# A change to a kernel

A Trainium2 kernel in raw Bass. Each change is traced through the code before it is run; then its result is given, and at the end why.

## The inputs

From the reference program:

~~~python
D_MODEL = 1024
BATCH = 1
SEQ = 512
DEPTH = 1
HEAD_DIM = 64
D_MIX = D_MODEL
N_FOX = (3 * D_MIX // 8) // HEAD_DIM
N_MOBA = (3 * D_MIX // 8) // HEAD_DIM
D_FOX = N_FOX * HEAD_DIM
D_MOBA = N_MOBA * HEAD_DIM
D_LRU = D_MIX - D_FOX - D_MOBA
LRU_GROUP = HEAD_DIM
N_LRU_GROUPS = D_LRU // LRU_GROUP
N_OUT_HEADS = D_MIX // HEAD_DIM
Q_BLOCK = 128
MOBA_BLOCK = 256
MOBA_TOPK = 3
MOBA_Q_CHUNK = 64
CONV_WIDTH = 4
LRU_C = 8.0
D_FF = -(-8 * D_MODEL // (3 * 256)) * 256
ALPHA = (2 * DEPTH) ** 0.25
BETA = (8 * DEPTH) ** -0.25
LN_EPS = 1e-5
RMS_EPS = 1e-6
NEG = -1e30
IN_SIZES = [D_FOX, D_FOX, D_FOX, N_FOX,
            D_MOBA, D_MOBA, D_MOBA,
            D_LRU, D_LRU]
N_IN = sum(IN_SIZES)
IN_SPLITS = [int(s) for s in np.cumsum(IN_SIZES)[:-1]]
kernel_name = "hymba_fox_moba_rglru_deepnorm"
~~~

The reference program's inputs, by name, type and shape:

~~~text
x: float32 [1, 512, 1024]
w_in: float32 [1, 1024, 2822]
b_fgate: float32 [1, 6]
conv_w: float32 [1, 4, 256]
conv_b: float32 [1, 256]
w_rgate: float32 [1, 4, 64, 64]
b_rgate: float32 [1, 256]
w_igate: float32 [1, 4, 64, 64]
b_igate: float32 [1, 256]
lru_lambda: float32 [1, 256]
out_norm_g: float32 [1, 1024]
w_out: float32 [1, 1024, 1024]
ln1_g: float32 [1, 1024]
ln1_b: float32 [1, 1024]
w_ffn_gate: float32 [1, 1024, 2816]
w_ffn_up: float32 [1, 1024, 2816]
w_ffn_down: float32 [1, 2816, 1024]
ln2_g: float32 [1, 1024]
ln2_b: float32 [1, 1024]
~~~

## The kernel

This version passes the check below. Parts that the changes do not touch are left out, as marked.

~~~python
import math
from contextlib import ExitStack
import concourse.bass as bass
from concourse import mybir
def hymba_layer(nc, x, w_in, b_fgate, conv_w, conv_b, w_rgate, b_rgate, w_igate, b_igate, lru_lambda,
                out_norm_g, w_out, ln1_g, ln1_b, w_ffn_gate, w_ffn_up, w_ffn_down, ln2_g, ln2_b, out):
    F32 = mybir.dt.float32
    F32R = mybir.dt.float32r
    ALU = mybir.AluOpType
    ACT = mybir.ActivationFunctionType
    P = 128
    _, S, D = x.shape
    DC = D // P
    ST = S // P
    NFOX = b_fgate.shape[1]
    DH = w_rgate.shape[2]
    DLRU = conv_b.shape[1]
    DFOX = NFOX * DH
    DMOBA = D - DLRU - DFOX
    F = w_ffn_gate.shape[2]
    FT = F // P
    CW = conv_w.shape[1]
    H2 = S
    PAIRS = (DFOX + DMOBA) // P
    FOXP = DFOX // P
    MOBAP = DMOBA // P
    LT = DLRU // P
    YT = D // P
    ALPHA = 2 ** 0.25
    SCALE = 1.0 / math.sqrt(DH)
    BIG = 1e30
    LRU_C = 8.0
    LN_EPS = 1e-5
    RMS_EPS = 1e-6
    BN = 512
    C_FQ, C_FK, C_FV, C_FF = 0, DFOX, 2 * DFOX, 3 * DFOX
    C_MQ = C_FF + NFOX
    C_MK = C_MQ + DMOBA
    C_MV = C_MK + DMOBA
    C_LX = C_MV + DMOBA
    C_LG = C_LX + DLRU
    U_FF = 2 * LT
    U_QKV = U_FF + 1
    U_OUT = U_QKV + 3 * PAIRS
    U_FFN = U_OUT + YT
    U_DOWN = U_FFN + 2 * FT
    SLOTS = 4
# ... lines 48 to 54 left out
    NORMS = YT
# ... lines 56 to 59 left out
    def sb(stack, name, shape, dt=F32):
        return stack.enter_context(nc.sbuf_tensor(name, shape, dt))
    def sem(name):
        return ctx.enter_context(nc.semaphore(name))
# ... lines 64 to 111 left out
    PT_STRIDE = S - P
    PT_COLS = (ST - 1) * PT_STRIDE + S
# ... lines 114 to 119 left out
    ffn = ExitStack()
    hid = sb(ffn, "hid", [P, FT * S])
    h_hi = sb(ffn, "h_hi", [P, SLOTS, S], F32R)
    h_lo = sb(ffn, "h_lo", [P, SLOTS, S], F32R)
# ... lines 124 to 127 left out
    def fg(k):
        return gb[0:NFOX, k // 2, k % 2 * S:(k % 2 + 1) * S] if k < 4 else yn[0:NFOX, YT + 3 - k, :]
    psum = ctx.enter_context(nc.psum_tensor("psum", [P, 8, H2], F32))
    B_SCORE, B_TRANS, B_OUT = 2, 4, 6
# ... lines 132 to 213 left out
    def f32(ap):
        return ap.bitcast(F32)
    def unit(u):
        return u % SLOTS
    def score_no(p, i, h):
        return (p * ST + i) * 2 + h + 1
    def by_key(buf, h, i):
        row = buf[:, h, i * P:(i + 1) * P]
        return bass.AP(row.tensor, row.offset, [row.ap[0], [PT_STRIDE, i + 1], [1, P]])
    def blocks(bank, n):
        return psum[:, bank, 0:n * P].rearrange("p (j c) -> p j c", c=P)
    mean_squares = psum[:, B_OUT + 1, 0:2 * ST]
    def x1_blocks(s, b):
        return psum[:, 2 * s + b, :].rearrange("p (c n) -> p c n", n=P)
    def heads(part):
        return vv[:, :, :, part * DH:(part + 1) * DH]
    def v_blocks():
        return psum[:, B_TRANS, :].rearrange("p (t h c) -> p t h c", t=ST, h=2)
    def wait_y(eng, n):
        if n < LT:
            eng.wait_ge(lru_done, n + 1)
        else:
            eng.wait_ge(half_added, 2 * (n - LT) + 2)
    R_CONV, R_CONVB, R_BR = 0, CW * LT, (CW + 1) * LT
    R_BI, R_LAM, R_G = R_BR + LT, R_BR + 2 * LT, R_BR + 3 * LT
    NPAR = R_G + YT
    PAR_DMAS = 7
    DOWN_TURNS = (FT - 6) // 4
    ATANH = [1.0 / (2 * n + 1) for n in range(1, 9)]
    block = ctx.enter_context(nc.Block())
    @block.sync
    def _(sp):
        def load(u, dst, src):
            if u >= SLOTS:
                sp.wait_ge(w_lo_done, u - SLOTS + 1)
            sp.dma_start(dst, src).then_inc(raw_in[unit(u)], 16)
        def by_chunk(u):
            return raw[:, unit(u), :].rearrange("p (c n) -> p c n", c=DC)
        W = D // ST
# ... lines 253 to 261 left out
        for n, m in enumerate(out_tiles):
            load(U_OUT + n, raw[:, unit(U_OUT + n), :], w_out[0, m * P:(m + 1) * P, :])
        with sp.Fori(0, FT // 2) as it:
            for k in range(4):
                u = U_FFN + k
# ... lines 267 to 269 left out
        for i, v in enumerate((ln2_g, ln2_b)):
            sp.wait_ge(x1_done, 2 * ST)
            sp.dma_start(gb[:, i, :], v[0].partition_broadcast(P)).then_inc(gb_in, 16)
        for f in range(FT):
            load(U_DOWN + f, raw[:, unit(U_DOWN + f), :], w_ffn_down[0, f * P:(f + 1) * P, :])
        for s in range(ST):
            for b in range(2 if s < ST - 1 else 1):
                cols = slice(b * BN, (b + 1) * BN)
                sp.wait_ge(out_ready, 2 * s + b + 1)
# ... lines 279 to 284 left out
        def settle(ins):
            steps[0] += 1
            ins.then_inc(pool_step, 1)
            pool.wait_ge(pool_step, steps[0])
# ... lines 289 to 317 left out
        def add_times(dst, a, c, b):
            settle(nc.gpsimd.tensor_scalar(fg(0), a, c, None, ALU.add))
            settle(nc.gpsimd.tensor_tensor(dst, fg(0), b, ALU.mult))
# ... lines 321 to 372 left out
    def _(act):
# ... lines 374 to 381 left out
        def split_w(u, turn=0):
            act.wait_ge(raw_in[unit(u)], turn * 16 + 16 * (u // SLOTS + 1))
            if u >= SLOTS:
                act.wait_ge(unit_used, turn * 4 + (u - SLOTS + 1))
            nc.scalar.activation(w_hi[:, unit(u), :], raw[:, unit(u), :], ACT.Copy).then_inc(w_hi_done, 1)
# ... lines 387 to 413 left out
        nc.scalar.activation(fg(0), psum[0:NFOX, U_FF % 2, :], ACT.Abs, bias=bf[:, 0:1]).then_inc(logexp_done, 1)
        act.wait_ge(logexp_done, 3)
        nc.scalar.activation(fg(1), fg(0), ACT.Exp, scale=-1.0).then_inc(logexp_done, 1)
        split_w(U_QKV + 2)
        act.wait_ge(log_decay_done, 2)
        act.wait_ge(gates_done, LT)
        for t in range(LT):
            nc.scalar.activation(a_t[:, t, :], ri[:, 0, t, :], ACT.Exp, scale=lam[:, 6, t:t + 1]).then_inc(decay_done, 1)
            nc.scalar.activation(th[:, t, :], ri[:, 0, t, :], ACT.Tanh, scale=lam[:, 7, t:t + 1]).then_inc(decay_done, 1)
        def q_high(p, u):
            act.wait_ge(unit_used, u + 1)
            nc.scalar.activation(q_hi[:, p % 2, :], psum[:, u % 2, :], ACT.Copy, scale=-SCALE).then_inc(q_hi_done, 1)
        def k_high(p, u):
            act.wait_ge(unit_used, u + 1)
            nc.scalar.activation(k_hi[:, p % 2, :], psum[:, u % 2, :], ACT.Copy).then_inc(k_hi_done, 1)
        def v_copy(p, u):
            act.wait_ge(unit_used, u + 1)
            if p >= 1:
                act.wait_ge(v_tr, p)
            nc.scalar.activation(vT[:, :], psum[:, u % 2, :], ACT.Copy).then_inc(vT_done, 1)
        def square(n):
            wait_y(act, n)
            if n >= 1:
                act.wait_ge(ms_mm, n)
            nc.scalar.activation(sq[:, :], yraw[:, n % 2, :], ACT.Square).then_inc(sq_done, 1)
        def rms(n):
            act.wait_ge(ms_mm, n + 1)
            if n >= 1:
                act.wait_ge(rstd_spread, n)
            nc.scalar.activation(log_ms[:, :], mean_squares, ACT.Ln, bias=eps[:, 0:1]).then_inc(ms_read, 1)
            act.wait_ge(ms_read, n + 1)
            nc.scalar.activation(rstd[:, :, :], log_ms[:, :].unsqueeze(2).to_broadcast([P, ST * 2, DH]), ACT.Exp,
                                 scale=-0.5).then_inc(rstd_done, 1)
        def rstd_rows(n, s):
            k = n * ST + s
            act.wait_ge(var_done, k + 1)
            r = rstd_ln[:, s % 2:s % 2 + 1]
            nc.scalar.activation(r, mv[:, s % 2, 1:2], ACT.Ln, bias=eps[:, 1:2]).then_inc(var_log, 1)
            act.wait_ge(var_log, k + 1)
            nc.scalar.activation(r, r, ACT.Exp, scale=-0.5).then_inc(rstd_ln_done, 1)
        def y_high(n):
            act.wait_ge(yn_done, n + 1)
            act.wait_ge(unit_used, U_OUT)
            nc.scalar.activation(a_hi[:, n, :], yn[:, n, :], ACT.Copy).then_inc(y_hi_done, 1)
        def exponentials(p, i):
            for h in range(2):
                n = score_no(p, i, h)
                act.wait_ge(masked, n)
                if n > 4:
                    act.wait_ge(p_tr, n - 4)
                nc.scalar.activation(prob[:, i % 2, h, 0:(i + 1) * P], smask[:, h, 0:(i + 1) * P], ACT.Exp, scale=-1.0,
                                     bias=nmax[:, h:h + 1], accum_out=rsum[:, h:h + 1]).then_inc(exps, 1)
        def transposed_hi(p, i):
            for h in range(2):
                act.wait_ge(p_tr, score_no(p, i, h))
                if i == 0 and p >= 1:
                    act.wait_ge(pv_done, 2 * (p - 1) + h + 1)
                nc.scalar.activation(by_key(pt_hi, h, i), blocks(B_TRANS + h, i + 1), ACT.Copy).then_inc(pt_hi_done, 1)
        def attend(p, u):
            more = p + 1 < PAIRS
            if not more:
                y_high(0)
            act.wait_ge(v_tr, p + 1)
            if p >= 1:
                act.wait_ge(pv_done, 2 * p)
            nc.scalar.activation(heads(0), v_blocks(), ACT.Copy).then_inc(v_hi_done, 1)
            exponentials(p, 0)
            if more:
                if p >= 1:
                    values_out(p - 1)
                split_w(u + 2)
                exponentials(p, 1)
            else:
                y_high(1)
                split_w(u + 2)
                exponentials(p, 1)
                values_out(p - 1)
            transposed_hi(p, 0)
            if p == 0:
                square(0)
                act.wait_ge(consts_made, 1)
                rms(0)
            square(p + 1)
            if more:
                q_high(p + 1, u)
            else:
                y_high(2)
            exponentials(p, 2)
            transposed_hi(p, 1)
            rms(p + 1)
            split_w(u + 3)
            exponentials(p, 3)
            transposed_hi(p, 2)
            if more:
                k_high(p + 1, u + 1)
                split_w(u + 4)
            else:
                y_high(3)
            transposed_hi(p, 3)
            if more:
                v_copy(p + 1, u + 2)
        def values_out(p):
            for h in range(2):
                act.wait_ge(pv_done, 2 * p + h + 1)
                if 2 * p + h >= 1:
                    act.wait_ge(half_added, 2 * p + h)
                nc.scalar.activation(otmp[:, :], psum[DH:P, B_OUT + h, :], ACT.Copy).then_inc(o_copied, 1)
        q_high(0, U_QKV)
        act.wait_ge(root_arg, 1)
        nc.scalar.activation(th[:, :, :], th[:, :, :], ACT.Sqrt).then_inc(root_done, 1)
        split_w(U_QKV + 3)
        nc.scalar.preload_act_table_set("natural_log_exp_and_others")
        k_high(0, U_QKV + 1)
        split_w(U_QKV + 4)
        v_copy(0, U_QKV + 2)
        for p in range(PAIRS):
            attend(p, U_QKV + 3 * (p + 1))
        values_out(PAIRS - 1)
        for n in range(LT + 2, NORMS - 1):
            y_high(n)
        square(NORMS - 1)
        rms(NORMS - 1)
        y_high(NORMS - 1)
        for n in range(SLOTS, YT):
            split_w(U_OUT + n)
        def x1_high(s):
            for b in range(2):
                act.wait_ge(x1_tr, 2 * s + b + 1)
                nc.scalar.activation(a_hi[:, 4 * b:4 * b + 4, s * P:(s + 1) * P], x1_blocks(s, b), ACT.Copy)\
                  .then_inc(x1_hi_done, 1)
        rstd_rows(0, 0)
        for s in range(1, ST - 1):
            rstd_rows(0, s)
            x1_high(s - 1)
        split_w(U_FFN)
        split_w(U_FFN + 1)
        x1_high(ST - 2)
        rstd_rows(0, ST - 1)
        x1_high(ST - 1)
        def ffn_turn(it):
            for f in range(2):
                for k in range(2):
                    split_w(U_FFN + 2 + 2 * f + k, it)
                act.wait_ge(unit_used, it * 4 + (U_FFN + 2 * f + 1))
                if it is not first:
                    act.wait_ge(hid_done, it * 2 + (f - 1))
                nc.scalar.activation(silu[:, f, :], psum[:, 2 * f, :], ACT.Silu).then_inc(silu_done, 1)
        first = 0
        ffn_turn(first)
        with act.Fori(1, FT // 2) as it:
            ffn_turn(it)
        def split_h(f, turn=0):
            if f >= SLOTS:
                act.wait_ge(unit_used, turn * 4 + (U_DOWN + f - SLOTS + 1))
            act.wait_ge(hid_done, turn * 4 + (f + 1))
            nc.scalar.activation(h_hi[:, f % SLOTS, :], hid[:, bass.ds(turn * (4 * S) + f * S, S)], ACT.Copy)\
              .then_inc(h_hi_done, 1)
        split_h(0)
        split_h(1)
        for f in range(2, 4):
            split_w(U_DOWN + f)
            split_h(f)
        with act.Fori(0, DOWN_TURNS) as it:
            for f in range(4, 8):
                split_w(U_DOWN + f, it)
                split_h(f, it)
        for f in range(FT - 2, FT):
            split_w(U_DOWN + f)
            split_h(f)
        nc.scalar.preload_act_table_set("natural_log_exp_and_others")
        for s in range(ST):
            rstd_rows(1, s)
        act.wait_ge(out_ready, 2 * ST)
        act.dma_start(out_v[:, ST - 1, BN:], z[:, (ST - 1) % 2, BN:]).then_inc(out_stored[(ST - 1) % 2], 16)
    @block.vector
    def _(dve):
        steps = [0]
        def step(ins):
            steps[0] += 1
            ins.then_inc(dve_step, 1)
            return steps[0]
        def settled(n=None):
            dve.wait_ge(dve_step, n or steps[0])
        def split_w(u, turn=0):
            dve.wait_ge(w_hi_done, turn * 4 + (u + 1))
            nc.vector.tensor_tensor(w_lo[:, unit(u), :], raw[:, unit(u), :], f32(w_hi[:, unit(u), :]), ALU.subtract)\
              .then_inc(w_lo_done, 1)
        def log_sigmoid(t):
            step(nc.vector.tensor_scalar(t(3), t(1), 2.0, None, ALU.add))
            settled()
            step(nc.vector.reciprocal(t(4), t(3)))
            settled()
            step(nc.vector.tensor_tensor(t(3), t(1), t(4), ALU.mult))
            settled()
            step(nc.vector.tensor_tensor(t(4), t(3), t(3), ALU.mult))
            settled()
            step(nc.vector.tensor_scalar(t(5), t(4), ATANH[-1], None, ALU.mult))
            for c in reversed(ATANH[:-1]):
                settled()
                step(nc.vector.scalar_tensor_tensor(t(5), t(5), c, t(4), ALU.add, ALU.mult))
            settled()
            step(nc.vector.scalar_tensor_tensor(t(5), t(5), 1.0, t(3), ALU.add, ALU.mult))
            settled()
            step(nc.vector.scalar_tensor_tensor(t(0), t(5), -2.0, t(2), ALU.mult, ALU.add))
            settled()
        def q_low(p, u):
            dve.wait_ge(q_hi_done, p + 1)
            nc.vector.scalar_tensor_tensor(q_lo[:, p % 2, :], psum[:, u % 2, :], -SCALE, f32(q_hi[:, p % 2, :]),
                                           ALU.mult, ALU.subtract).then_inc(q_lo_done, 1)
        def k_low(p, u):
            dve.wait_ge(k_hi_done, p + 1)
            nc.vector.tensor_tensor(k_lo[:, p % 2, :], psum[:, u % 2, :], f32(k_hi[:, p % 2, :]), ALU.subtract)\
              .then_inc(k_lo_done, 1)
        for c in range(DC):
            if c == 2:
                split_w(0)
            dve.wait_ge(x_hi_done, c + 1)
            nc.vector.tensor_tensor(a_lo[:, c, :], psum[:, 2 + c % 6, :], f32(a_hi[:, c, :]), ALU.subtract)\
              .then_inc(x_lo_done, 1)
        split_w(1)
        dve.wait_ge(par_tr, 1)
        nc.vector.tensor_copy(par[:, 0:NPAR], psum[:, 7, 0:NPAR]).then_inc(par_done, 1)
        dve.wait_ge(par_done, 1)
        for t in range(LT):
            split_w(t + 2)
            dve.wait_ge(xb_done, t + 1)
            dve.wait_ge(pad_made, 1)
            def tap(j):
                n = R_CONV + j * LT + t
                return xb[:, t, j:j + S], par[:, n:n + 1]
            src, w = tap(CW - 1)
            step(nc.vector.tensor_scalar(xc[:, t, :], src, w, par[:, R_CONVB + t:R_CONVB + t + 1], ALU.mult, ALU.add))
            for j in reversed(range(CW - 1)):
                src, w = tap(j)
                settled()
                ins = nc.vector.scalar_tensor_tensor(xc[:, t, :], src, w, xc[:, t, :], ALU.mult, ALU.add)
# ... lines 650 to 652 left out
        split_w(LT + 2)
        split_w(LT + 3)
        split_w(LT + 4)
        dve.wait_ge(logexp_done, 2)
        step(nc.vector.tensor_scalar(lam[:, 2, :], par[:, R_LAM:R_LAM + LT], 0.0, None, ALU.min))
        log_sigmoid(lambda k: lam[:, k, :])
        for k, sign in ((6, 1.0), (7, -1.0)):
            nc.vector.tensor_scalar(lam[:, k, :], lam[:, 0, :], sign * LRU_C, None, ALU.mult).then_inc(log_decay_done, 1)
        dve.wait_ge(logexp_done, 4)
        nc.vector.tensor_scalar(fg(2), psum[0:NFOX, U_FF % 2, :], bf[:, 0:1], 0.0, ALU.add, ALU.min)\
          .then_inc(ff_read, 1)
        split_w(U_QKV + 2)
        q_low(0, U_QKV)
        dve.wait_ge(decay_done, 2 * LT)
        dve.wait_ge(gates_done, 2 * LT)
        sq_a = xb[:, :, 0:S]
        step(nc.vector.tensor_tensor(sq_a, a_t[:, :, :], a_t[:, :, :], ALU.mult))
        settled()
        step(nc.vector.scalar_tensor_tensor(th[:, :, :], sq_a, 1.0, th[:, :, :], ALU.add, ALU.mult))
        settled()
        nc.vector.tensor_scalar(th[:, :, :], th[:, :, :], 1e-32, None, ALU.max).then_inc(root_arg, 1)
        split_w(U_QKV + 3)
        step(nc.vector.tensor_tensor(xc[:, :, :], ri[:, 1, :, :], xc[:, :, :], ALU.mult))
        settled()
        k_low(0, U_QKV + 1)
        dve.wait_ge(root_done, 1)
        step(nc.vector.tensor_tensor(th[:, :, :], th[:, :, :], xc[:, :, :], ALU.mult))
        settled()
        for t in range(LT):
            step(nc.vector.tensor_tensor_scan(xb[:, t, 0:S], a_t[:, t, :], th[:, t, :], 0.0, ALU.mult, ALU.add))
        dve.wait_ge(gelu_done, LT)
        settled()
        for t in range(LT):
            nc.vector.tensor_tensor(yraw[:, t, :], xb[:, t, 0:S], lg[:, t, :], ALU.mult).then_inc(lru_done, 1)
        def norm(n):
            dve.wait_ge(rstd_spread, n + 1)
            g = R_G + y_tile[n]
            nc.vector.scalar_tensor_tensor(yn[:, n, :], yraw[:, n % 2, :], par[:, g:g + 1],
                                           psum[:, B_OUT, :], ALU.mult, ALU.mult).then_inc(yn_done, 1)
        def y_low(n):
            dve.wait_ge(y_hi_done, n + 1)
            nc.vector.tensor_tensor(a_lo[:, n, :], yn[:, n, :], f32(a_hi[:, n, :]), ALU.subtract).then_inc(y_lo_done, 1)
        def mask_scores(p, i):
            w = (i + 1) * P
            for h in range(2):
                n = score_no(p, i, h)
                dve.wait_ge(scores, n)
                if n > 2:
                    dve.wait_ge(exps, n - 2)
                nc.vector.tensor_tensor_reduce(out=smask[:, h, 0:w], in0=psum[:, B_SCORE + h, 0:w], in1=mask[:, S - w:S],
                                               scale=1.0, scalar=BIG, op0=ALU.add, op1=ALU.min,
                                               accum_out=nmax[:, h:h + 1]).then_inc(masked, 1)
        def normalise(p, i):
            for h in range(2):
                dve.wait_ge(exps, score_no(p, i, h))
                step(nc.vector.reciprocal(rinv[:, h:h + 1], rsum[:, h:h + 1]))
            for h in range(2):
                settled()
                row = prob[:, i % 2, h, 0:(i + 1) * P]
                nc.vector.tensor_scalar(row, row, rinv[:, h:h + 1], None, ALU.mult).then_inc(probs, 1)
        def transposed_lo(p, i):
            for h in range(2):
                dve.wait_ge(pt_hi_done, score_no(p, i, h))
                nc.vector.tensor_tensor(by_key(pt_lo, h, i), blocks(B_TRANS + h, i + 1), f32(by_key(pt_hi, h, i)),
                                        ALU.subtract).then_inc(pt_lo_done, 1)
        def attend(p, u):
            more = p + 1 < PAIRS
            if not more:
                y_low(0)
            mask_scores(p, 0)
            dve.wait_ge(v_hi_done, p + 1)
            nc.vector.tensor_tensor(heads(1), v_blocks(), f32(heads(0)), ALU.subtract).then_inc(v_lo_done, 1)
            normalise(p, 0)
            if not more:
                y_low(1)
            mask_scores(p, 1)
            if p >= 1 and more:
                values_sum(p - 1)
            split_w(u + 2)
            normalise(p, 1)
            if not more:
                values_sum(p - 1)
            transposed_lo(p, 0)
            if p == MOBAP - 1:
                dve.wait_ge(forget_log, 1)
                nc.vector.tensor_tensor_scan(fg(1), f32(fox_g[0:NFOX, :]), fg(0), 0.0, ALU.mult, ALU.add)\
                  .then_inc(forget_sum, 1)
            mask_scores(p, 2)
            if p == 0:
                norm(0)
            if more:
                q_low(p + 1, u)
            else:
                y_low(2)
            transposed_lo(p, 1)
            normalise(p, 2)
            mask_scores(p, 3)
            split_w(u + 3)
            normalise(p, 3)
            transposed_lo(p, 2)
            norm(p + 1)
            if more:
                k_low(p + 1, u + 1)
                split_w(u + 4)
            else:
                y_low(3)
            transposed_lo(p, 3)
        def values_sum(p):
            for h in range(2):
                dve.wait_ge(o_copied, 2 * p + h + 1)
                nc.vector.tensor_tensor(yraw[h * DH:(h + 1) * DH, (p + LT) % 2, :], psum[0:DH, B_OUT + h, :],
                                        otmp[:, :], ALU.add).then_inc(half_added, 1)
        split_w(U_QKV + 4)
        dve.wait_ge(consts_made, 1)
        for p in range(PAIRS):
            attend(p, U_QKV + 3 * (p + 1))
        values_sum(PAIRS - 1)
        for n in range(LT + 2, NORMS - 1):
            y_low(n)
        norm(NORMS - 1)
        y_low(NORMS - 1)
        for n in range(SLOTS, YT):
            split_w(U_OUT + n)
        def layer_norm(n, s, dst, summed, done, between=None):
            k = n * ST + s
            m = mv[:, s % 2, :]
            root = root_t[:, s % 2, 2:3]
            half = [slice(b * BN, (b + 1) * BN) for b in range(2)]
            zs = [z[:, s % 2, half[b]] for b in range(2)]
            added = []
            for b in range(2):
                dve.wait_ge(summed, 2 * s + b + 1)
                added.append(step(nc.vector.scalar_tensor_tensor(zs[b], x_nat[:, s, half[b]], ALPHA,
                                                                 psum[:, 2 * s + b, :], ALU.mult, ALU.add)))
            for b in range(2):
                settled(added[b])
                step(nc.vector.bn_stats(stats[:, s % 2, b, :], zs[b]))
            settled()
            nc.vector.bn_aggr(m, stats[:, s % 2, :, :].rearrange("p b k -> p (b k)")).then_inc(var_done, 1)
            dve.wait_ge(var_done, k + 1)
            scaled = [step(nc.vector.scalar_tensor_tensor(zs[b], zs[b], m[:, 0:1], gb[:, 0, half[b]],
                                                          ALU.subtract, ALU.mult)) for b in range(2)]
            if between and s == ST - 1:
                between()
            dve.wait_ge(root_refined, k + 1)
            for b in range(2):
                settled(scaled[b])
                nc.vector.scalar_tensor_tensor(dst[:, half[b]], zs[b], root, gb[:, 1, half[b]],
                                               ALU.mult, ALU.add).then_inc(done, 1)
            if between and s < ST - 1:
                between()
        def x1_low(s):
            for b in range(2):
                dve.wait_ge(x1_hi_done, 2 * s + b + 1)
                cols = slice(s * P, (s + 1) * P)
                nc.vector.tensor_tensor(a_lo[:, 4 * b:4 * b + 4, cols], x1_blocks(s, b),
                                        f32(a_hi[:, 4 * b:4 * b + 4, cols]), ALU.subtract).then_inc(x1_lo_done, 1)
        dve.wait_ge(gb_in, 32)
        for s in range(ST):
            layer_norm(0, s, x_nat[:, s, :], rows_mixed, x1_done, (lambda: x1_low(s - 1)) if s >= 1 else None)
        x1_low(ST - 1)
        dve.wait_ge(w_lo_done, U_FFN + 2)
        def ffn_turn(it):
            for f in range(2):
                for k in range(2):
                    split_w(U_FFN + 2 + 2 * f + k, it)
                dve.wait_ge(silu_done, it * 2 + (f + 1))
                dve.wait_ge(unit_used, it * 4 + (U_FFN + 2 * f + 2))
                nc.vector.tensor_tensor(hid[:, bass.ds(it * (2 * S) + f * S, S)], psum[:, 2 * f + 1, :], silu[:, f, :],
                                        ALU.mult).then_inc(hid_done, 1)
        ffn_turn(0)
        with dve.Fori(1, FT // 2) as it:
            ffn_turn(it)
        def split_h(f, turn=0):
            dve.wait_ge(h_hi_done, turn * 4 + (f + 1))
            nc.vector.tensor_tensor(h_lo[:, f % SLOTS, :], hid[:, bass.ds(turn * (4 * S) + f * S, S)],
                                    f32(h_hi[:, f % SLOTS, :]), ALU.subtract).then_inc(h_lo_done, 1)
        split_h(0)
        split_h(1)
        for f in range(2, 4):
            split_w(U_DOWN + f)
            split_h(f)
        with dve.Fori(0, DOWN_TURNS) as it:
            for f in range(4, 8):
                split_w(U_DOWN + f, it)
                split_h(f, it)
        for f in range(FT - 2, FT):
            split_w(U_DOWN + f)
            split_h(f)
        dve.wait_ge(gb_in, 64)
        for s in range(ST):
            if s >= 2:
                dve.wait_ge(out_stored[s % 2], 32 * (s // 2))
            layer_norm(1, s, z[:, s % 2, :], rows_down, out_ready)
    @block.tensor
    def _(pe):
        def three(dst, s_hi, s_lo, m_hi, m_lo, start, stop):
            nc.tensor.matmul(dst, s_hi, m_hi, start=start, stop=False)
            nc.tensor.matmul(dst, s_hi, m_lo, start=False, stop=False)
            return nc.tensor.matmul(dst, s_lo, m_hi, start=False, stop=stop)
        def unit_ready(u, turn=0):
            pe.wait_ge(w_lo_done, turn * 4 + (u + 1))
        def chunk(dst, u, c, rows=slice(0, S)):
            cols = slice(c * P, (c + 1) * P)
            return three(dst, w_hi[:, unit(u), cols], w_lo[:, unit(u), cols], a_hi[:, c, rows], a_lo[:, c, rows],
                         c == 0, c == DC - 1)
        def bank_free(u):
            v = u - 2
            if 0 <= v < LT:
                pe.wait_ge(xb_done, v + 1)
            elif LT <= v < 2 * LT:
                pe.wait_ge(gelu_done, v - LT + 1)
            elif v == U_FF:
                pe.wait_ge(ff_read, 1)
            elif v > U_FF:
                p, k = divmod(v - U_QKV, 3)
                pe.wait_ge((q_lo_done, k_lo_done, vT_done)[k], p + 1)
        def project(u, quarter):
            if quarter == 0:
                unit_ready(u)
                bank_free(u)
            for c in range(2 * quarter, 2 * quarter + 2):
                if u == 0:
                    pe.wait_ge(x_lo_done, c + 1)
                last = chunk(psum[:, u % 2, :], u, c)
            if quarter == 3:
                last.then_inc(unit_used, 1)
        def gates():
            pe.wait_ge(conv_done, LT)
            pe.wait_ge(gate_in, 16 * 4 * LT)
            for g in range(2):
                for t in range(LT):
                    last = nc.tensor.matmul(psum[:, 2 + g * LT + t, :], gate_w[:, g * LT + t, :], xc[:, t, :],
                                            start=True, stop=True)
            last.then_inc(gates_mm, 1)
        def mean_square(n):
            pe.wait_ge(sq_done, n + 1)
            if n >= 1:
                pe.wait_ge(ms_read, n)
            for t in range(ST):
                last = nc.tensor.matmul(mean_squares[:, 2 * t:2 * t + 2], sq[:, t * P:(t + 1) * P], headmean[:, :],
                                        start=True, stop=True)
            last.then_inc(ms_mm, 1)
        def spread_rstd(n):
            pe.wait_ge(rstd_done, n + 1)
            if n >= 1:
                pe.wait_ge(yn_done, n)
            for t in range(ST):
                last = nc.tensor.transpose(psum[:, B_OUT, t * P:(t + 1) * P], rstd[:, 2 * t:2 * t + 2, :]
                                           .rearrange("p h c -> p (h c)"), ident[:, :])
            last.then_inc(rstd_spread, 1)
        def transpose_v(p):
            pe.wait_ge(vT_done, p + 1)
            if p >= 1:
                pe.wait_ge(pt_lo_done, score_no(p - 1, ST - 1, 0))
            for t in range(ST):
                last = nc.tensor.transpose(psum[:, B_TRANS, t * P:(t + 1) * P], vT[:, t * P:(t + 1) * P], ident[:, :])
            last.then_inc(v_tr, 1)
        def score(p, i):
            w = (i + 1) * P
            if i == 0:
                pe.wait_ge(q_lo_done, p + 1)
                pe.wait_ge(k_lo_done, p + 1)
            for h in range(2):
                n = score_no(p, i, h)
                if n > 2:
                    pe.wait_ge(masked, n - 2)
                dst = psum[:, B_SCORE + h, 0:w]
                rows = slice(h * DH, (h + 1) * DH)
                cols = slice(i * P, (i + 1) * P)
                fox = p >= MOBAP
                if fox:
                    pe.wait_ge(fox_q_done, 2 * (p - MOBAP) + h + 1)
                    nc.tensor.matmul(dst, fox_q[:, h, cols], fox_k[:, 0:w], start=True, stop=False)
                b = p % 2
                three(dst, q_hi[rows, b, cols], q_lo[rows, b, cols], k_hi[rows, b, 0:w], k_lo[rows, b, 0:w],
                      not fox, True).then_inc(scores, 1)
        def transpose_p(p, i):
            for h in range(2):
                n = score_no(p, i, h)
                pe.wait_ge(probs, n)
                if n > 2:
                    pe.wait_ge(pt_lo_done, n - 2)
                if i == 0 and h == 0:
                    pe.wait_ge(v_lo_done, p + 1)
                for j in range(i + 1):
                    last = nc.tensor.transpose(psum[:, B_TRANS + h, j * P:(j + 1) * P],
                                               prob[:, i % 2, h, j * P:(j + 1) * P], ident[:, :])
                last.then_inc(p_tr, 1)
        def values(p, h):
            pe.wait_ge(pt_lo_done, score_no(p, ST - 1, h))
            pe.wait_ge(yn_done, p + 2)
            if p >= 1:
                pe.wait_ge(half_added, 2 * (p - 1) + h + 1)
            for j in range(ST):
                cols = slice(j * PT_STRIDE + j * P, j * PT_STRIDE + S)
                for buf in (pt_hi, pt_lo):
                    last = nc.tensor.matmul(psum[:, B_OUT + h, j * P:S], vv[:, j, h, :], buf[:, h, cols],
                                            start=(j == 0 and buf is pt_hi), stop=(j == ST - 1 and buf is pt_lo))
            last.then_inc(pv_done, 1)
        def rows_times(s, a_parts, w_slot, first, last_one, only=None):
            hi, lo = (a[:, s * P:(s + 1) * P] for a in a_parts)
            steps = [(hi, w_hi, 0), (hi, w_hi, 1), (hi, w_lo, 0), (hi, w_lo, 1), (lo, w_hi, 0), (lo, w_hi, 1)]
            for k in (only if only is not None else range(6)):
                a, w, half = steps[k]
                last = nc.tensor.matmul(psum[:, 2 * s + half, :], a, w[:, w_slot, half * S:(half + 1) * S],
                                        start=first and k < 2, stop=last_one and k >= 4)
            return last
        HALF = [(0, 2, 4), (1, 3, 5)]
        def mix_rows(s, n, only=None):
            if s == 0 or n >= SLOTS:
                unit_ready(U_OUT + n)
                pe.wait_ge(y_lo_done, n + 1)
            return rows_times(s, (a_hi[:, n, :], a_lo[:, n, :]), unit(U_OUT + n), n == 0, n == YT - 1, only)
        def attend(p, beside):
            take = iter(beside)
            def piece(n=1):
                for _ in range(n):
                    next(take)()
            if p + 1 == PAIRS:
                transpose_v(p)
                score(p, 0)
                piece()
                score(p, 1)
                piece(2)
                transpose_p(p, 0)
                piece()
                score(p, 2)
                piece()
                transpose_p(p, 1)
                piece()
                score(p, 3)
                mean_square(p + 1)
                piece(2)
                transpose_p(p, 2)
                spread_rstd(p + 1)
                piece(3)
                transpose_p(p, 3)
                piece()
                values(p, 0)
                values(p, 1)
                return
            piece()
            transpose_v(p)
            score(p, 0)
            piece()
            score(p, 1)
            piece()
            transpose_p(p, 0)
            piece()
            if p == 0:
                mean_square(0)
            score(p, 2)
            if p == 0:
                spread_rstd(0)
            piece()
            transpose_p(p, 1)
            mean_square(p + 1)
            piece()
            score(p, 3)
            transpose_p(p, 2)
            spread_rstd(p + 1)
            piece(3)
            transpose_p(p, 3)
            piece()
            values(p, 0)
            piece()
            values(p, 1)
            piece()
        pe.wait_ge(ident_made, 1)
        for c in range(DC):
            pe.wait_ge(x_in[c * ST // DC], 16)
            if c >= 6:
                pe.wait_ge(x_lo_done, c - 5)
            for t in range(ST):
                last = nc.tensor.transpose(psum[:, 2 + c % 6, t * P:(t + 1) * P], x_nat[:, t, c * P:(c + 1) * P],
                                           ident[:, :])
            last.then_inc(x_tr, 1)
        for u in range(U_FF):
            for quarter in range(4):
                project(u, quarter)
            if u == 0:
                pe.wait_ge(par_in, 16 * PAR_DMAS)
                pe.wait_ge(x_lo_done, DC)
                nc.tensor.transpose(psum[:, 7, 0:NPAR], par_rows[0:NPAR, :], ident[0:NPAR, 0:NPAR]).then_inc(par_tr, 1)
            if u == U_FF - 2:
                gates()
        for u in range(U_FF, U_QKV + 3):
            for quarter in range(4):
                project(u, quarter)
        pe.wait_ge(gates_done, 2 * LT)
        for p in range(PAIRS):
            u = U_QKV + 3 * (p + 1)
            if p + 1 < PAIRS:
                beside = [(lambda v=u + k // 4, q=k % 4: project(v, q)) for k in range(12)]
            else:
                beside = [(lambda n=k // 3, t=k % 3: mix_rows(0, n, (2 * t, 2 * t + 1))) for k in range(12)]
            attend(p, beside)
        pe.wait_ge(masked, score_no(PAIRS - 1, ST - 1, 1))
        for n in range(SLOTS):
            mix_rows(1, n)
        mean_square(NORMS - 1)
        pe.wait_ge(pt_lo_done, score_no(PAIRS - 1, ST - 1, 1))
        for n in range(SLOTS):
            mix_rows(2, n)
            if n == 1:
                spread_rstd(NORMS - 1)
        pe.wait_ge(yn_done, NORMS)
        for n in range(SLOTS):
            mix_rows(3, n).then_inc(unit_used, 1)
        def transpose_x1(s):
            for c in range(DC):
                if c % 4 == 0:
                    pe.wait_ge(x1_done, 2 * s + c // 4 + 1)
                last = nc.tensor.transpose(psum[:, 2 * s + c // 4, (c % 4) * P:(c % 4 + 1) * P],
                                           x_nat[:, s, c * P:(c + 1) * P], ident[:, :])
                if c % 4 == 3:
                    last.then_inc(x1_tr, 1)
                elif c == 0 and s == ST - 2:
                    last.then_inc(unit_used, 1)
        for n in range(SLOTS, YT - 1):
# ... lines 1074 to 1076 left out
        for s in range(1, ST):
            for b in range(2):
                for n in range(SLOTS, YT):
                    last = mix_rows(s, n, HALF[b])
                    if s == ST - 1 and b == 1 and n < YT - 1:
                        last.then_inc(unit_used, 1)
                last.then_inc(rows_mixed, 1)
            if s >= 1:
                transpose_x1(s - 1)
        for rows in range(2):
# ... lines 1087 to 1094 left out
            if rows == 0:
                transpose_x1(ST - 1)
        def ffn_turn(it, units=range(4)):
            for k in units:
                unit_ready(U_FFN + k, it)
                if it is not first:
                    pe.wait_ge((silu_done, hid_done)[k % 2], it * 2 + (k // 2 - 1))
                for c in range(DC):
                    last = chunk(psum[:, k, :], U_FFN + k, c)
                last.then_inc(unit_used, 1)
        first = 0
        ffn_turn(first, range(2, 4))
        with pe.Fori(1, FT // 2) as it:
            ffn_turn(it)
        def down(f, s, only=None):
            return rows_times(s, (h_hi[:, f % SLOTS, :], h_lo[:, f % SLOTS, :]), unit(U_DOWN + f),
                              f == 0, f == FT - 1, only)
        def down_ready(f, turn=0):
            unit_ready(U_DOWN + f, turn)
            pe.wait_ge(h_lo_done, turn * 4 + (f + 1))
        for f in range(2):
            down_ready(f)
            for k in range(ST):
                s = (k + 2) % ST
                if f == 0 and s == 0:
                    pe.wait_ge(silu_done, FT)
                    pe.wait_ge(hid_done, FT)
                last = down(f, s)
            last.then_inc(unit_used, 1)
        with pe.Fori(0, DOWN_TURNS) as it:
            for f in range(2, 6):
                down_ready(f, it)
                for s in range(ST):
                    last = down(f, s)
                last.then_inc(unit_used, 1)
        for f in range(FT - 4, FT - 1):
            down_ready(f)
            down(f, 0)
        down_ready(FT - 1)
        for b in range(2):
            down(FT - 1, 0, HALF[b]).then_inc(rows_down, 1)
        for s in range(1, ST):
            for b in range(2):
                for f in range(FT - 4, FT):
                    last = down(f, s, HALF[b])
                last.then_inc(rows_down, 1)
    ctx.close()
_INS = ['x', 'w_in', 'b_fgate', 'conv_w', 'conv_b', 'w_rgate', 'b_rgate', 'w_igate', 'b_igate', 'lru_lambda',
        'out_norm_g', 'w_out', 'ln1_g', 'ln1_b', 'w_ffn_gate', 'w_ffn_up', 'w_ffn_down', 'ln2_g', 'ln2_b']
def kernel(**inputs):
    import numpy as np
    import concourse.bacc as bacc
    from concourse.bass_utils import run_bass_kernel_spmd
    nc = bacc.Bacc("TRN2", target_bir_lowering=False, num_devices=1)
    arrays, args = {}, []
    for name in _INS:
        a = np.ascontiguousarray(inputs[name])
        arrays[f"in_{name}_dram"] = a
        args.append(nc.dram_tensor(f"in_{name}_dram", a.shape, mybir.dt.from_np(a.dtype), kind="ExternalInput").ap())
    shape = np.shape(inputs['x'])
    args.append(nc.dram_tensor("out_0_dram", shape, mybir.dt.float32, kind="ExternalOutput").ap())
# ... lines 1156 to 1159 left out
~~~

## The check

Each version is built for the chip and then run in the instruction-level simulator with its race detector on. The run must end, and the outputs must be finite and agree with the reference within bounds. A version can fail by a data race, a semaphore race, a deadlock, NaN or inf, wrong values, a read of memory that it has not written, or a refusal by the build. The simulator fills memory that was never written with NaN and refuses most reads of bytes that still belong to an earlier tile. The race detector takes semaphore waits and drains, with what follows from them, as order. Queue order serves between TensorE's matmuls and transposes, except in the row-tile case below; on another engine it does not order a compute instruction's write after an earlier compute instruction's read, whatever the distance. It also counts as data races, when nothing orders them, two engines on one PSUM bank and 32-partition quadrant, reads included; two matmuls from different row tiles of one tiling mode into one bank and quadrant; and two Pool instructions in which different Q7 cores both read or both write the same 16 partitions, the cores being counted from each operand's start partition. A wait on an engine's compute instruction covers its earlier compute instructions. Most reads of SBUF or PSUM bytes last written under another tensor's name are refused, padding included.

## Change 1, to the kernel above

~~~diff
--- before.py
+++ after.py
@@ -500,7 +500,10 @@
                 y_high(2)
             exponentials(p, 2)
             transposed_hi(p, 1)
-            rms(p + 1)
+            if more:
+                rms(p + 1)
+            else:
+                y_high(3)
             split_w(u + 3)
             exponentials(p, 3)
             transposed_hi(p, 2)
@@ -508,7 +511,7 @@
                 k_high(p + 1, u + 1)
                 split_w(u + 4)
             else:
-                y_high(3)
+                rms(p + 1)
             transposed_hi(p, 3)
             if more:
                 v_copy(p + 1, u + 2)
@@ -560,7 +563,7 @@
                 nc.scalar.activation(silu[:, f, :], psum[:, 2 * f, :], ACT.Silu).then_inc(silu_done, 1)
         first = 0
         ffn_turn(first)
-        with act.Fori(1, FT // 2) as it:
+        with act.Fori(1, FT // 2 - 1) as it:
             ffn_turn(it)
         def split_h(f, turn=0):
             if f >= SLOTS:
@@ -570,6 +573,7 @@
               .then_inc(h_hi_done, 1)
         split_h(0)
         split_h(1)
+        ffn_turn(FT // 2 - 1)
         for f in range(2, 4):
             split_w(U_DOWN + f)
             split_h(f)
@@ -726,13 +730,15 @@
             if not more:
                 y_low(1)
             mask_scores(p, 1)
-            if p >= 1 and more:
+            if more:
+                if p >= 1:
+                    values_sum(p - 1)
+                split_w(u + 2)
+            normalise(p, 1)
+            transposed_lo(p, 0)
+            if not more:
+                split_w(u + 2)
                 values_sum(p - 1)
-            split_w(u + 2)
-            normalise(p, 1)
-            if not more:
-                values_sum(p - 1)
-            transposed_lo(p, 0)
             if p == MOBAP - 1:
                 dve.wait_ge(forget_log, 1)
                 nc.vector.tensor_tensor_scan(fg(1), f32(fox_g[0:NFOX, :]), fg(0), 0.0, ALU.mult, ALU.add)\
@@ -746,6 +752,8 @@
                 y_low(2)
             transposed_lo(p, 1)
             normalise(p, 2)
+            if not more:
+                y_low(3)
             mask_scores(p, 3)
             split_w(u + 3)
             normalise(p, 3)
@@ -754,8 +762,6 @@
             if more:
                 k_low(p + 1, u + 1)
                 split_w(u + 4)
-            else:
-                y_low(3)
             transposed_lo(p, 3)
         def values_sum(p):
             for h in range(2):
@@ -821,7 +827,7 @@
                 nc.vector.tensor_tensor(hid[:, bass.ds(it * (2 * S) + f * S, S)], psum[:, 2 * f + 1, :], silu[:, f, :],
                                         ALU.mult).then_inc(hid_done, 1)
         ffn_turn(0)
-        with dve.Fori(1, FT // 2) as it:
+        with dve.Fori(1, FT // 2 - 1) as it:
             ffn_turn(it)
         def split_h(f, turn=0):
             dve.wait_ge(h_hi_done, turn * 4 + (f + 1))
@@ -829,6 +835,7 @@
                                     f32(h_hi[:, f % SLOTS, :]), ALU.subtract).then_inc(h_lo_done, 1)
         split_h(0)
         split_h(1)
+        ffn_turn(FT // 2 - 1)
         for f in range(2, 4):
             split_w(U_DOWN + f)
             split_h(f)
@@ -985,10 +992,10 @@
                 mean_square(p + 1)
                 piece(2)
                 transpose_p(p, 2)
+                piece(2)
+                transpose_p(p, 3)
                 spread_rstd(p + 1)
-                piece(3)
-                transpose_p(p, 3)
-                piece()
+                piece(2)
                 values(p, 0)
                 values(p, 1)
                 return
~~~

### Trace

1. The diff, in order.
 - ACT `attend`, last pair: `y_high(3)` and `rms(p + 1)` trade places. Touches `a_hi`, `log_ms`, `rstd`, bank 7, `y_hi_done`, `ms_read`, `rstd_done`.
 - ACT FFN: the loop stops one turn early, and `ffn_turn(FT // 2 - 1)` follows `split_h(1)`. Touches `h_hi`, `hid`, `silu`.
 - DVE `attend`: in the last pair `split_w(u + 2)` and `values_sum(p - 1)` move behind `normalise(p, 1)` and `transposed_lo(p, 0)`. Touches `w_lo`, `yraw`, banks 4 to 7, `half_added`.
 - DVE: `y_low(3)` moves to after `normalise(p, 2)`. Touches `a_lo`, `y_lo_done`.
 - DVE FFN: the same split of the loop as on ACT.
 - PE `attend`, last pair: `spread_rstd` moves behind `transpose_p(p, 3)`, with pieces regrouped. Touches banks 0, 1, 4, 5, 6.

2. Constants. ST = 4, PAIRS = 6, LT = 2, YT = 8, MOBAP = 3, D_FF = 2816, so FT = 22. U_FF = 4, U_QKV = 5, U_OUT = 23, U_FFN = 31, U_DOWN = 75. The last pair is p = 5 with u = 23, and `score_no(5, 0, 0)` = (20)·2 + 0 + 1 = 41.

3. Swap of `y_high(3)` and `rms(6)` on ACT. `y_high(3)` waits `yn_done` ≥ 4 and `unit_used` ≥ 23. `norm(3)` ran on DVE in pair 2, and unit 22 is the last projection, issued in pair 4. Both values exist before pair 5 needs them. `rms(6)` waits `ms_mm` ≥ 7, and its result feeds `spread_rstd(6)`, which PE now issues after `transpose_p(5, 3)`. ACT reaches `rms(6)` after `transposed_hi(5, 2)`, which needs only `transpose_p(5, 2)`, issued earlier. This swap makes no cycle by itself.

4. FFN loop on ACT and DVE. Turns 1 to 9 run in the loop, then turn 10 is called with a plain integer. `if it is not first` is true for 10. Turn 10 splits units 33 + 40 to 36 + 40, that is 73 to 76, and writes `hid` columns 10240 to 11263 of 11264, within bounds. `split_h(0)` waits `hid_done` ≥ 1 and `split_h(1)` waits 2, both met in turn 0. DVE waits `h_hi_done` ≥ 1 and 2, which ACT gives before its own turn 10.

5. Does the earlier `h_lo_done` let PE overwrite FFN banks too soon? Previously it implied that turn 10 was over on DVE. `down(0, s)` starts with s = 2 and 3, banks 4 to 7, which the FFN does not use. Before s = 0 come `pe.wait_ge(silu_done, FT)` and `pe.wait_ge(hid_done, FT)`, both 22, covering the readers of banks 0 to 3. `h_hi` slots 0 and 1 have no earlier user of that name. The FFN part closes.

6. DVE hunk for pairs with `more`. For p = 0 to 4 the order is still `values_sum(p - 1)` where p ≥ 1, `split_w`, `normalise(p, 1)`, `transposed_lo(p, 0)`. Nothing moves there.

7. DVE hunk for p = 5. The new queue is: `mask_scores(5, 1)`, `normalise(5, 1)`, `transposed_lo(5, 0)`, `split_w(25)`, `values_sum(4)`. The ACT queue here, which the diff leaves alone, is: `exponentials(5, 0)`, `y_high(1)`, `split_w(25)`, `exponentials(5, 1)`, `values_out(4)`, `transposed_hi(5, 0)`. The question is whether ACT needs anything from `values_sum(4)` before it can give `transposed_lo(5, 0)` its input.

8. `transposed_lo(5, 0)` begins with `dve.wait_ge(pt_hi_done, score_no(p, i, h))`, that is 41. `transposed_hi` increments `pt_hi_done` 8 times per pair, so pairs 0 to 4 bring it to 40. The 41st comes only from `transposed_hi(5, 0)`, h = 0, which stands after `values_out(4)` on ACT.

9. `values_out(4)`: h = 0 waits `pv_done` ≥ 9 and `act.wait_ge(half_added, 2 * p + h)` = 8. `values_sum(0)` to `values_sum(3)` give 2 each, so 8 is there; the copy runs and `o_copied` becomes 9. For h = 1 the waits are `pv_done` ≥ 10 and `half_added` ≥ 9. The guard exists because `otmp` is a single buffer that DVE must read before ACT overwrites it. The 9th increment is `values_sum(4)`, h = 0.

10. That `values_sum(4)` is now behind `transposed_lo(5, 0)` on DVE. The loop is: ACT at `values_out(4)`, h = 1, waits for `half_added` = 9; DVE at `transposed_lo(5, 0)`, h = 0, waits for `pt_hi_done` = 41; each needed increment sits behind the other engine's wait. The Trainium skill's page on PSUM states that the ScalarE and VectorE queues are strict FIFO, so neither engine can step past. Before the change `values_sum(4)` came before `transposed_lo(5, 0)`, and the two halves alternated freely.

11. Can another increment break it? In the printed lines `half_added` is incremented only in `values_sum` and `pt_hi_done` only in `transposed_hi`. The totals match the waits: `square(6)` wants 2·4 + 2 = 10, which is exactly five `values_sum` calls. No schedule of other engines can help.

12. Do the engines reach these points? ACT's `split_w(25)` waits on the load and `unit_used` ≥ 22, given by PE in pair 4. The load of unit 25 waits for `w_lo_done` ≥ 22, from a `split_w(21)` on DVE in pair 4. `exponentials(5, 1)` needs `masked` from `mask_scores(5, 1)`, which stands before the blocked DVE wait, and scores (5, 1) follow one piece on PE that needs only units and `y_lo` already produced. So both engines arrive.

13. PE hunk, briefly. Pieces sum to 1+2+1+1+1+2+2+2 = 12, matching the iterator. `spread_rstd(6)` writes bank 6 after `rstd_done` ≥ 7, which descends from `half_added` ≥ 10, so the readers of bank 6 are finished. Only progress is lacking.

14. Weighing. The FFN split, the `y_high`/`rms` swap and the PE regrouping close on printed waits. The moved `values_sum(4)` makes a two-engine cycle that holds on every schedule in pair 5, and no printed line before it introduces a race. The forecast is a hang, with ACT on `half_added` and DVE on `pt_hi_done`.

Verdict before the run: it deadlocks (chance of passing: 2 in 100).

### Result

The version deadlocked.

~~~text
DeadlockException: Deadlock detected!
simulate(): machine quiescent with 16 timeline(s) still parked — deadlock:
  Core 0: DVE waits for ACT, ACT waits for DVE.
  The program has branches, so an instruction said to be still to come may never run.
  Core 0: DVE is stuck at I-1877 (TensorTensor, kernel.py:720): pt_hi_done (Sem155) is 40 and must be >= 41. ACT I-950 (Activation, kernel.py:471) would add 1, but comes 2
~~~

## Trying a fix

Step 10 found this fault. The message shows its DVE half: `pt_hi_done` is 40 and `transposed_lo(5, 0)` needs 41. ACT I-950, in `transposed_hi`, would give it. It stands behind `values_out(4)`, so ACT needs the same reordering; the message's last line is cut.

~~~diff
--- before.py
+++ after.py
@@ -488,6 +488,7 @@
                 split_w(u + 2)
                 exponentials(p, 1)
+            transposed_hi(p, 0)
+            if not more:
                 values_out(p - 1)
-            transposed_hi(p, 0)
             if p == 0:
                 square(0)
~~~

`transposed_hi(5, 0)` needs `p_tr` 41 and 42 and `pv_done` 9 and 10, none behind `values_sum(4)`. DVE can then pass `transposed_lo(5, 0)`, and the two halves of `values_out(4)` and `values_sum(4)` alternate on unchanged waits. `square(6)` still follows both. All counts stay the same. The remaining risk is a second fault in the FFN split, hidden so far, whose printed waits and left-out allocations appear sound. Chance of passing: 88 in 100.

The patched version passed the check.

The pass confirms that moving `values_out(4)` behind `transposed_hi(5, 0)` cures the deadlock in the simulator; the patched version was not run on a chip. All of the change stays. ACT gives up copying ahead of `transposed_hi(5, 0)`. Moving `values_sum(p - 1)` back before `transposed_lo(p, 0)` would also break this cycle by the printed waits, at the cost of that move; it was not run. The forecast's "left-out allocations appear sound" was a guess at unprinted lines. No run tested the FFN split alone.

## Why change 1 failed

The deciding rule comes from the code: a wait cannot be met when its only increment stands behind another engine's wait, and that wait's only increment stands behind the first. The Trainium skill's PSUM page adds that ScalarE and VectorE queues are strict FIFO, so a chip would hang too (not run). Before the change, matching queue orders protected these lines: each engine finished its half of the `otmp` exchange before its part of the transposed block.

The trace in hindsight. The forecast was right, and for the real cause. Steps 8 to 10 decided it. Step 11 holds: `half_added` has 2·6 = 12 increments in all, the last two from `values_sum(5)` after the loop, and the 9th and 10th come only from `values_sum(4)`. Two details are false, and the finding rests on neither. Step 1 has `values_sum(p - 1)` move behind `normalise(p, 1)`, which it already followed in the last pair; it moved only behind `transposed_lo(p, 0)` and `split_w(u + 2)` stayed ahead of it. Step 12 puts `split_w(21)` on DVE in pair 4; it is `split_w(u + 4)` of pair 3, where u = 17, so the load of unit 25 is freed earlier still.

Step 12's claim that DVE arrives is settled by the message. That ACT stands at the `half_added` wait follows from the printed queues, and the patched version's pass agrees with it; the shown part of the message does not name that wait. The doubts closed in steps 3, 5 and 13, on the swap, the FFN banks and the moved `spread_rstd`, are settled for the checker by the patched version passing with those edits in place, though none of them was tested alone. Step 12 touched left-out lines for the loads. The cycle itself does not rest on them; that ACT gets as far as its wait does, and the patched version, which issues the same loads, passed.

To carry over. When a block on one in-order engine moves past a wait, list the partner engine's blocks that wait for its increments (here through the single buffer `otmp`, guarded by `half_added`), and check that the partner's queue reaches the awaited increment before it needs one from the moved block.
